# A change to a kernel

A Trainium2 kernel in raw Bass. Each change is traced through the code before it is run; then its result is given, and at the end why.

## The inputs

From the reference program:

~~~python
D_MODEL = 1024
BATCH = 1
SEQ = 1024
DEPTH = 1
DEC_BATCH = 8
DEC_SEQ = 1
PAST_LEN = 2048
PAGE_SIZE = 128
HEAD_DIM = 64
GLA_HEADS = 4
GLA_LOWRANK = 16
GLA_TAU = 16.0
GLA_CHUNK = 64
NSA_HEADS = 8
NSA_KV_HEADS = 2
NSA_GROUP = NSA_HEADS // NSA_KV_HEADS
CMP_BLOCK = 32
CMP_STRIDE = 16
CMP_HIDDEN = 64
SEL_BLOCK = 64
SEL_RATIO = SEL_BLOCK // CMP_STRIDE
SEL_TOPK = 16
WINDOW = 512
NSA_QBLOCK = 128
FORCE_SCORE = 1.0e4
MLSTM_HEADS = 4
MLSTM_CHUNK = 64
CONV_WIDTH = 4
D_FF = 4 * D_MODEL
EPS = 1e-6
GLA_W = GLA_HEADS * HEAD_DIM
NSA_W = NSA_HEADS * HEAD_DIM
KV_W = NSA_KV_HEADS * HEAD_DIM
MLSTM_W = MLSTM_HEADS * HEAD_DIM
MIX_W = GLA_W + NSA_W + MLSTM_W
IN_SPLITS = (GLA_W, GLA_W, GLA_W, GLA_W, GLA_LOWRANK,
             NSA_W, KV_W, KV_W, KV_W, KV_W, KV_W, KV_W, 3 * NSA_HEADS,
             MLSTM_W, MLSTM_W, MLSTM_HEADS, MLSTM_HEADS, MLSTM_W)
IN_W = sum(IN_SPLITS)
kernel_name = 'hybrid_gla_nsa_mlstm_step'
~~~

The reference program's inputs, by name, type and shape:

~~~text
x_prompt: float32 [1, 1024, 1024]
x_sample: float32 [8, 1, 1024]
cache_nsa_kv: float32 [1, 160, 128, 4, 2, 64]
cache_nsa_win: float32 [1, 8, 512, 2, 2, 64]
state_gla: float32 [1, 8, 4, 64, 64]
state_mlstm_c: float32 [1, 8, 4, 64, 64]
state_mlstm_n: float32 [1, 8, 4, 64]
state_mlstm_m: float32 [1, 8, 4]
state_mlstm_conv: float32 [1, 8, 3, 256]
page_table: int32 [8, 16]
norm1_g: float32 [1, 1024]
w_in: float32 [1, 1024, 3120]
gla_a_w: float32 [1, 16, 256]
gla_a_b: float32 [1, 256]
gla_norm_g: float32 [1, 64]
nsa_qk_g: float32 [1, 4, 64]
nsa_gate_b: float32 [1, 24]
cmp_pe: float32 [1, 2, 32, 64]
cmp_w1: float32 [1, 2, 32, 64, 64]
cmp_b1: float32 [1, 2, 64]
cmp_w2: float32 [1, 2, 64, 64]
cmp_b2: float32 [1, 2, 64]
ml_conv_w: float32 [1, 4, 256]
ml_conv_b: float32 [1, 256]
ml_wq: float32 [1, 4, 64, 64]
ml_wk: float32 [1, 4, 64, 64]
ml_gate_b: float32 [1, 2, 4]
ml_norm_g: float32 [1, 64]
ml_skip: float32 [1, 256]
w_out: float32 [1, 1024, 1024]
norm2_g: float32 [1, 1024]
w_up: float32 [1, 1024, 4096]
w_down: float32 [1, 4096, 1024]
~~~

## The kernel

This version passes the check below. Parts that the changes do not touch are left out, as marked.

~~~python
import concourse.bass as bass
from concourse import mybir
from contextlib import ExitStack
F32 = mybir.dt.float32
F32R = mybir.dt.float32r
U32 = mybir.dt.uint32
I32 = mybir.dt.int32
ACT = mybir.ActivationFunctionType
ALU = mybir.AluOpType
AX = mybir.AxisListType
ds = bass.ds
P = 128
D = 1024
T = 1024
NS = 8
TT = T + NS
NT = 3
TC = TT // NT
KD = D // P
TQ = T // P
# ... lines 21 to 27 left out
def semaphores(nc, ctx, stage):
# ... lines 29 to 33 left out
    def sem(name):
        held.append(nc.alloc_semaphore(f"{stage}_{name}"))
        return held[-1]
# ... lines 37 to 42 left out
        last = nc.tensor.matmul(out, wL, mH, start=False, stop=(k == n - 1))
# ... lines 44 to 49 left out
NB = T // 16 - 1
# ... lines 51 to 57 left out
def project_and_prepare(nc, io, keep):
# ... lines 59 to 63 left out
    ident, ones, eps, hold = keep["ident"], keep["ones"], keep["eps"], keep["hold"]
    nat, gnat = keep["rows_nat"], keep["gates_nat"]
# ... lines 66 to 72 left out
    cols = [slice(third * TC, (third + 1) * TC) for third in range(NT)]
    with ExitStack() as ctx:
        sb = lambda n, s, d=F32: ctx.enter_context(nc.sbuf_tensor(n, s, d))
        sem = semaphores(nc, ctx, "project")
# ... lines 77 to 108 left out
        L = [ctx.enter_context(nc.psum_tensor(f"pl{i}", [P, 512], F32)) for i in range(3)]
# ... lines 110 to 132 left out
        with nc.Block() as block:
# ... lines 134 to 280 left out
            def _(pe):
# ... lines 282 to 510 left out
            def _(act):
# ... lines 512 to 582 left out
                def roots(n):
                    for third in range(NT):
                        act.wait_ge(ssq_done, 3 * n + third + 1)
                        nc.scalar.activation(qt[:, n % 2, cols[third]], L[third][:, 0:TC], ACT.Sqrt,
                                             scale=1.0 / HD, bias=eps[:, :]).then_inc(rt_ready, 1)
# ... lines 588 to 606 left out
                nc.scalar.activation(ngs, zb[32:56, 0, :], ACT.Sigmoid, bias=ngb[:, :]).then_inc(gates_ready, 1)
# ... lines 608 to 622 left out
                nc.scalar.activation(t4, t4, ACT.Ln, bias=1.0).then_inc(ls_ln, 1)
# ... lines 624 to 627 left out
                nc.scalar.activation(gnat[0:NS, 8, :], naturals[0:NS, 192:216], ACT.Copy).then_inc(n_copied, 1)
                act.wait_ge(em_ready, 1)
                nc.scalar.activation(R[64:68, :], fc, ACT.Exp).then_inc(rows_ready, 1)
                nc.scalar.activation(R[96:100, :], mm[:, 1:1 + T], ACT.Exp, scale=-1.0).then_inc(rows_ready, 1)
# ... lines 632 to 647 left out
                for slot in range(2):
                    act.wait_ge(hid_ready, slot + 1)
                    nc.scalar.activation(sg[:, slot, :, 0:NB], hid[:, slot, :, 0:NB], ACT.Sigmoid,
                                         bias=cbias[:, slot:slot + 1]).then_inc(act_sig, 1)
# ... lines 652 to 656 left out
                kv = L[2][0:64, 0:2 * NB].rearrange("p (h n) -> p h n", h=2)
                nc.scalar.activation(kcmp[:, :, 0:NB], kv, ACT.Identity, bias=b2[:, 0:1]).then_inc(kc_copied, 1)
                nc.scalar.activation(ksq[:, :, 0:NB], kv, ACT.Square, bias=b2[:, 0:1]).then_inc(kc_copied, 1)
# ... lines 660 to 663 left out
                nc.scalar.activation(krt[:, :, 0:NB], L[1][0:64, 0:2 * NB].rearrange("p (h n) -> p h n", h=2), ACT.Sqrt,
                                     scale=1.0 / HD, bias=eps[0:64, :]).then_inc(krt_ready, 1)
# ... lines 666 to 715 left out
            def _(dve):
# ... lines 717 to 724 left out
                def gained(t):
# ... lines 726 to 729 left out
                    nc.vector.tensor_tensor(hc[:, t % 2, :, 0:n], xTr[t % 7][:, :, 0:n],
                                            g1[:, :].unsqueeze(2).broadcast_to([P, KD, n]), ALU.mult).then_inc(hc_ready, 1)
                def low_rows(t):
                    n = P if t < TQ else NS
                    dve.wait_ge(hH_ready, t + 1)
                    nc.vector.tensor_tensor(hL[:, :, t * P:t * P + n], hc[:, t % 2, :, 0:n], hH[:, :, t * P:t * P + n].bitcast(F32),
                                            ALU.subtract).then_inc(hL_ready, 1)
                    dve.wait_ge(rms_ready, t + 1)
                    nc.vector.reciprocal(rstd[:, t * P:t * P + n], rstd[:, t * P:t * P + n]).then_inc(rstd_ready, 1)
                def low_weights(s):
                    dve.wait_ge(wH_ready, s + 1)
                    nc.vector.tensor_tensor(winL[:, s % 2, :, :], raw[:, :, :], winH[:, s % 2, :, :].bitcast(F32), ALU.subtract).then_inc(wL_ready, 1)
                def scale_z(s, third):
# ... lines 743 to 747 left out
                    nc.vector.tensor_tensor(dst, Z[n % 3][:, 0:TC], rstd[:, cols[third]], ALU.mult).then_inc(z_copied, 1)
# ... lines 749 to 770 left out
                def gate_sums():
                    nc.vector.tensor_tensor_scan(fc, resets[0:4, :, :].rearrange("p i t -> p (i t)"), gf, 0.0, ALU.mult, ALU.add)
                    nc.vector.drain()
                    nc.vector.tensor_tensor(R[0:4, :], fc, mm[:, 1:1 + T], ALU.subtract).then_inc(rows_ready, 1)
                    nc.vector.tensor_tensor(R[32:36, :], gi, fc, ALU.subtract).then_inc(rows_ready, 1)
# ... lines 776 to 778 left out
                    nc.vector.tensor_tensor(fc.rearrange("p (i t) -> p i t", t=CH), fc.rearrange("p (i t) -> p i t", t=CH),
                                            mm[:, 0:T].rearrange("p (i t) -> p i t", t=CH)[:, :, 0:1].broadcast_to([4, NCH, CH]),
# ... lines 781 to 804 left out
                def normal(n, s, third):
                    gain = g4[:, 0:1] if n >= 2 else g4[:, 2:3] if n == 0 else g4[:, 3:4]
                    dve.wait_ge(rt_ready, 3 * n + third + 1)
                    nc.vector.reciprocal(qt[:, n % 2, cols[third]], qt[:, n % 2, cols[third]])
                    nc.vector.drain()
                    last = nc.vector.scalar_tensor_tensor(out=zb[:, ring(s), cols[third]], in0=zb[:, ring(s), cols[third]], scalar=gain,
                                                          in1=qt[:, n % 2, cols[third]], op0=ALU.mult, op1=ALU.mult)
# ... lines 812 to 901 left out
                nc.vector.reciprocal(krt[:, :, 0:NB], krt[:, :, 0:NB])
# ... lines 903 to 955 left out
BIG = 1e30
FULL, WIN, CMP = 1, 2, 0
# ... lines 958 to 1002 stand in the diff
def load_decode(sp, io, at, loaded):
    q2, ksn, kwn, v_new, gates, gbias, pages = (at[k] for k in ("q2", "ksn", "kwn", "v_new", "gates", "gbias", "pages"))
    for p in range(NPAGE):
        sp.dma_start(pages[p * 8:p * 8 + 8, :], io["page_table"][:, p:p + 1].rearrange("s a -> a s").broadcast_to([8, NS])).then_inc(loaded, 16)
    for h in range(2):
        rows = slice(h * 64, h * 64 + 64)
# ... lines 1009 to 1018 left out
def attend_prompt(nc, io, keep, at_dec):
    ident, nat, gnat, kcmp, vcmp, oT = (keep[k] for k in ("ident", "rows_nat", "gates_nat", "kcmpT", "vcmp", "nsaT"))
    sched = Schedule()
    NU = len(sched.units)
    with ExitStack() as ctx:
        sb = lambda n, s, d=F32: ctx.enter_context(nc.sbuf_tensor(n, s, d))
        sem = semaphores(nc, ctx, "attend")
        kHL, kLH = sb("kHL", [P, 4, T], F32R), sb("kLH", [P, 4, T], F32R)
# ... lines 1027 to 1033 stand in the diff
        free2 = keep["hs"][:, :, :, :].rearrange("p i h e -> p (i h e)")
        ptT = [free2[:, n * 4 * P:(n + 1) * 4 * P] for n in range(4)]
# ... lines 1036 to 1059 stand in the diff
                nc.gpsimd.memset(masks_at[:, :, :], 0.0).then_inc(masks, 1)
                pool.wait_ge(masks, 1)
                nc.gpsimd.affine_select(out=diag, in_=diag, compare_op=ALU.is_ge, fill=-BIG,
                                        base=0, pattern=[[-1, P]], channel_multiplier=1)
                nc.gpsimd.affine_select(out=edge, in_=edge, compare_op=ALU.is_gt, fill=-BIG,
                                        base=0, pattern=[[1, P]], channel_multiplier=-1)
                nc.gpsimd.affine_select(out=cmask, in_=cmask, compare_op=ALU.is_ge, fill=-BIG,
# ... lines 1067 to 1072 stand in the diff
                    for at in (0, 64):
                        sp.dma_start(qraw[i % 2][at:at + 64, :, :],
                                     io["qkT"][0:4 * P, i * P:(i + 1) * P].rearrange("(h d) t -> d h t", d=64)).then_inc(q_in[i % 2], 16)
                keys = io["qkT"][4 * P:6 * P, 0:T].rearrange("(n d) t -> d n t", d=64)
                for part, cols in enumerate((slice(0, 2 * P), slice(2 * P, T))):
                    for at in (0, 64):
# ... lines 1079 to 1085 stand in the diff
            @block.tensor
            def _(pe):
# ... lines 1088 to 1099 stand in the diff
                        nc.tensor.matmul(bank[:, 0:4 * P], ident_r[:, :], cmask_r[:, i, :].unsqueeze(1).broadcast_to([P, 4, P]),
                                         start=True, stop=False)
                        for h in range(4):
                            q = qS[:, i % 2, kv * 4 + h, :]
                            nc.tensor.matmul(bank[:, h * P:(h + 1) * P], q, cHL[:, kv, :], start=False, stop=False)
# ... lines 1105 to 1127 stand in the diff
                    if kind != CMP and n == first + 1:
                        pe.wait_ge(scaled, sched.scaled_at[u + 1])
                    if n >= 2:
                        by_act, by_dve = sched.copied(n - 1)
                        pe.wait_ge(copied_a if n % 2 == 0 else copied_v, by_act if n % 2 == 0 else by_dve)
                    bank = PT[n % 2]
                    if kind == CMP:
                        for at, h in enumerate((0, 2, 1, 3)):
# ... lines 1136 to 1150 stand in the diff
                    src = ptT[n % 4]
                    halves = (slice(0, 64), slice(64, P))
                    if kind == CMP:
                        if tile_of(u) >= 2:
                            pe.wait_ge(o_used, tile_of(u) - 1)
                        for g in range(2):
# ... lines 1157 to 1168 stand in the diff
                    score(s)
                behind = []
                for u in range(NU):
                    groups, steps = sched.spread(u)
                    for k, n in enumerate(groups):
                        for s in steps[k]:
                            score(s)
                        turn(n)
                        behind.append(n)
# ... lines 1178 to 1180 left out
                    for s in steps[len(groups)]:
# ... lines 1182 to 1185 left out
            def _(act):
                def high_keys(part):
                    sets, cols = chunks[part]
                    act.wait_ge(k_in[min(part, 1)], 32)
                    nc.scalar.activation(kHL[:, sets, cols], kraw[:, sets, cols], ACT.Copy)
                    nc.scalar.activation(kLH[:, sets, cols], kraw[:, sets, cols], ACT.Copy).then_inc(k_high, 1)
# ... lines 1192 to 1195 left out
                for mask_r, mask in ((diag_r, diag), (edge_r, edge), (ident_r, ident[:, :])):
                    nc.scalar.activation(mask_r[:, :], mask, ACT.Copy)
                nc.scalar.activation(cmask_r[:, :, :], cmask, ACT.Copy).then_inc(masks_r, 1)
                act.wait_ge(masks_r, 1)
# ... lines 1200 to 1216 stand in the diff
                        last.then_inc(p_ready, 1)
# ... lines 1218 to 1226 stand in the diff
                    if n >= 4:
                        act.wait_ge(pv_done, n - 3)
                    w = 4 * P if kind == CMP else 2 * len(pair) * P
# ... lines 1230 to 1250 stand in the diff
                            exponentials(s)
                        if n % 2 == 0:
                            copy_turned(n)
                        if n - 4 in ends:
# ... lines 1255 to 1261 stand in the diff
            def _(dve):
# ... lines 1263 to 1285 stand in the diff
                        nc.vector.reduce_max(mx[:, :], bank[:, 0:4 * P].rearrange("p (h c) -> p h c", h=4), AX.X)
# ... lines 1287 to 1296 stand in the diff
                        nc.vector.tensor_scalar(crs[:, t % 2, :], cden[:, t % 2, :], 1e-30, None, ALU.max)
                        nc.vector.drain()
                        nc.vector.reciprocal(crs[:, t % 2, :], crs[:, t % 2, :])
                        nc.vector.drain()
                        for h in range(4):
                            gate = (kv * 4 + h) * 3 + CMP
                            last = nc.vector.tensor_scalar(pc[t % 2][:, h, :], pc[t % 2][:, h, :], crs[:, t % 2, h:h + 1],
# ... lines 1304 to 1318 stand in the diff
                    dve.wait_ge(pt_done, n + 1)
                    if n >= 4:
                        dve.wait_ge(pv_done, n - 3)
                    w = 4 * P if kind == CMP else 2 * len(pair) * P
                    nc.vector.tensor_copy(ptT[n % 4][:, 0:w], PT[n % 2][:, 0:w]).then_inc(copied_v, 1)
                ready = []
                def take_step(s):
                    row_max(s)
                    if ready:
# ... lines 1328 to 1342 stand in the diff
                    for k, n in enumerate(groups):
                        for s in steps[k]:
                            take_step(s)
                        if n % 2:
# ... lines 1347 to 1354 stand in the diff
NBD = NG16 - 1
WIN_ROWS = 512
NL = 7
KEND, QIN = 7, 8
def gla_and_gather(nc, io, keep, at):
    ident, vnat, decay, onat = (keep[k] for k in ("ident", "v_nat", "decay", "onat"))
    q2, gbias, qbd, q64, gates, rows_of, of_rows, pages, sTa, hid = (
        at[k] for k in ("q2", "gbias", "qbd", "q64", "gates", "rows_of", "of_rows", "pages", "sTa", "hid"))
    zT = io["zT"]
    cache = io["cache_nsa_kv"].rearrange("l n (g r) k h d -> (l n g) (r k h d)", r=8)
    with ExitStack() as ctx:
        sb = lambda n, s, d=F32: ctx.enter_context(nc.sbuf_tensor(n, s, d))
        sem = semaphores(nc, ctx, "gla")
# ... lines 1368 to 1378 left out
        kv = [rows[:, half, :].rearrange("p (r k h d) -> p r k h d", r=8, k=4, h=2) for half in range(2)]
# ... lines 1380 to 1392 left out
        def copies(s, n):
            own = by_act if n in by_act else by_dve
            return len(own) * s + own.index(n) + 1
# ... lines 1396 to 1406 left out
        with nc.Block() as block:
            @block.sync
            def _(sp):
# ... lines 1410 to 1416 left out
                for s in range(NS):
# ... lines 1418 to 1420 left out
                    for half in range(2):
                        sp.wait_ge(gathered[half], 16 * (s + 1))
                        sp.dma_start(io["vS"][s, :, half * 8:half * 8 + 8, :].rearrange("p r (h d) -> p r h d", h=2),
                                     kv[half][:, :, 3, :, :]).then_inc(v_stored[half], 16)
                sp.wait_ge(g_updated, NCH)
                for h in range(4):
                    rws, cols = slice((h % 2) * 64, (h % 2) * 64 + 64), slice((h % 2) * 64, (h % 2) * 64 + 64)
                    sp.dma_start(io["out6"][0, 0, h, :, :], G[rws, h // 2, cols]).then_inc(states_out, 16)
# ... lines 1429 to 1432 left out
            def _(pool):
# ... lines 1434 to 1447 left out
                def keys(c):
# ... lines 1449 to 1452 left out
                    nc.gpsimd.tensor_tensor(kd[c % 2][:, :, :, :], zq[:, c % 2, 2:4, :].unsqueeze(2).broadcast_to([P, HP, 8, P]),
# ... lines 1454 to 1489 left out
                keys(0)
                for c in range(NCH - 1):
                    gather(c + 1, 0)
                    keys(c + 1)
                    gather(c + 1, 1)
            @block.tensor
            def _(pe):
                def fill(s, n):
# ... lines 1498 to 1503 left out
                    for u in range(4):
                        token = kv[half][:, (f % 2) * 4 + u, f // 2, :, :].rearrange("p h d -> p (h d)")
                        last = nc.tensor.transpose(TP[n % 2][:, u * P:(u + 1) * P], token, ident[:, :])
                    last.then_inc(f_done, 1)
                def use(s, n):
                    half, f = n // 6, n % 6
                    pe.wait_ge(copied_a if n in by_act else copied_v, copies(s, n))
                    if f < 4:
# ... lines 1512 to 1516 left out
                        for u in range(4):
                            r = half * 8 + (f % 2) * 4 + u
                            for h in range(2):
                                rws = slice(h * 64, h * 64 + 64)
# ... lines 1521 to 1589 left out
            def _(act):
# ... lines 1591 to 1606 left out
                def decays(c):
                    nc.scalar.drain()
                    nc.scalar.activation(dd[c % 2][:, :, :, :], dd[c % 2][:, :, :, :], ACT.Exp, scale=-1.0 / 16.0).then_inc(factors, 1)
# ... lines 1610 to 1628 left out
            def _(dve):
# ... lines 1630 to 1686 left out
                def add_hidden(s):
                    dve.wait_ge(hid_copied, s + 1)
                    for h in range(2):
                        own = hid[h * 64:h * 64 + 64, :, s, 0:NBD]
# ... lines 1691 to 1720 left out
STEP_AT = 2112
GATE_AT = 16512
def place_steps(sb, keep):
    hold = keep["hold"]
    wide = lambda n: hold[:, STEP_AT + n * HP * NS * 65:STEP_AT + (n + 1) * HP * NS * 65].rearrange("p (k s e) -> p k s e", k=HP, s=NS)
# ... lines 1726 to 1734 left out
def load_steps(sp, io, at, loads):
# ... lines 1736 to 1741 left out
    for h in range(4):
# ... lines 1743 to 1745 left out
        sp.dma_start(at["vb"][rws, hp, :, 0:64], zS[:, GV + h * 64:GV + h * 64 + 64].unsqueeze(0).broadcast_to([64, NS, 64])).then_inc(loads, 16)
        sp.dma_start(at["vm"][rws, hp, :, 0:64], zS[:, MV + h * 64:MV + h * 64 + 64].unsqueeze(0).broadcast_to([64, NS, 64])).then_inc(loads, 16)
        sp.dma_start(at["Cs"][rws, hp, :, 64:65], io["state_mlstm_n"][0, :, h, :].rearrange("s (d a) -> d s a", a=1)).then_inc(loads, 16)
        sp.dma_start(at["m0"][rws, hp, :], io["state_mlstm_m"][0, :, h:h + 1].rearrange("s a -> a s").broadcast_to([64, NS])).then_inc(loads, 16)
# ... lines 1750 to 1755 left out
def constants_of_steps(nc, pool, keep, at, laid):
    ident, w2, cbias, b2 = keep["ident"], keep["w2"], keep["cbias"], keep["b2"]
# ... lines 1758 to 1782 left out
        last = nc.gpsimd.tensor_copy(b2k[rws, :], b2[:, 0:1])
# ... lines 1784 to 1791 left out
def mlstm_prompt(nc, io, keep, at):
    ident, vnat, mqk, mknat, R, RN, hs = (keep[k] for k in ("ident", "v_nat", "mqk", "mk_nat", "rows", "rows_cols", "hs"))
    with ExitStack() as ctx:
        sb = lambda n, s, d=F32: ctx.enter_context(nc.sbuf_tensor(n, s, d))
        sem = semaphores(nc, ctx, "mlstm")
        sel4, sel127 = sb("sel4", [4, 4, P]), sb("sel127", [P, P])
        maskT, maskT_r, ident_r = sb("maskT", [P, 4, P]), sb("maskT_r", [P, 4, P], F32R), sb("ident_m", [P, P], F32R)
# ... lines 1799 to 1805 left out
        pb = ctx.enter_context(nc.psum_tensor("pbm", [P, 1024], F32))
        pa, pn, pd, pc = (ctx.enter_context(nc.psum_tensor(n, [P, 512], F32)) for n in ("pam", "pnm", "pdm", "pcm"))
        pair = pb[:, :].rearrange("p (b x) -> p b x", b=2)[:, :, 0:2 * P].rearrange("p b (k t) -> p b k t", k=2)
        setup, masks_r, wc_done, wc_ready, pw_done, w_ready, st_done, p_ready, kw_ready = (
# ... lines 1810 to 1812 left out
        with nc.Block() as block:
            @block.sync
            def _(sp):
                load_steps(sp, io, at, step_in)
                sp.wait_ge(c_updated, NCH)
                for h in range(4):
                    rws, col = slice((h % 2) * 64, (h % 2) * 64 + 64), (h % 2) * 65
# ... lines 1820 to 1825 left out
            def _(pool):
# ... lines 1827 to 1841 left out
            def _(pe):
# ... lines 1843 to 1884 left out
            def _(act):
# ... lines 1886 to 1900 left out
            def _(dve):
# ... lines 1902 to 1913 left out
                for c in range(NCH):
# ... lines 1915 to 1918 left out
                    for h in range(4):
                        rws, col = slice((h % 2) * 64, (h % 2) * 64 + 64), (h % 2) * 65
# ... lines 1921 to 1932 left out
def decode_steps(nc, io, keep, at):
    ident, eps, ones, mixS, mqd, dcd = (keep[k] for k in ("ident", "eps", "ones", "mixS", "mqk_dec", "decay_dec"))
    onat, hs, RN, uact = (keep[k] for k in ("onat", "hs", "rows_cols", "uact"))
# ... lines 1936 to 1938 left out
        at[n] for n in ("win", "qp", "own8", "pick64", "oN", "q64", "kwn", "v_new", "gates", "rows_of", "of_rows"))
    with ExitStack() as ctx:
        sb = lambda n, s, d=F32: ctx.enter_context(nc.sbuf_tensor(n, s, d))
        sem = semaphores(nc, ctx, "step")
        kv = sb("kvd", [P, HP, NS, 65])
# ... lines 1944 to 1950 left out
        own = sb("ownw", [P, 8, 64])
        o4 = sb("o4w", [P, 64])
        t16, sn, mx, den, en, vrep = (sb("t16", [NR, 16]), sb("snw", [NR, 1]), sb("mxw", [NR, 1]), sb("denw", [NR, 1]),
# ... lines 1954 to 1958 left out
        SC, SM, PT, AV, RG, RM = (ctx.enter_context(nc.psum_tensor(n, [P, 512], F32)) for n in ("psc", "psm", "ppt", "pav", "prg", "prm"))
        zeroed, kt_done, copied_v, copied_a, sc_done, new_done, mx_ready, p_ready, pt_done, pt_copied, av_done, reduced, nat_done = (
# ... lines 1961 to 1967 left out
        heads = lambda bank, n: bank[0:64, n * 32:n * 32 + 32].rearrange("p (a k s) -> p a k s", a=2, k=2)
        with nc.Block() as block:
            @block.gpsimd
            def _(pool):
# ... lines 1972 to 1982 left out
            def _(sp):
# ... lines 1984 to 1998 left out
            def _(pe):
# ... lines 2000 to 2200 left out
    ident, eps, ones, g4, b2, mixS = (keep[k] for k in ("ident", "eps", "ones", "g4", "b2", "mixS"))
    qp, ip, own8, pick64, oN, w2d, cb, b2k = (at[n] for n in ("qp", "ip", "own8", "pick64", "oN", "w2d", "cb", "b2k"))
    q64, gates, rows_of, of_rows, ksn, v_new, sTa, hid = (
        at[k] for k in ("q64", "gates", "rows_of", "of_rows", "ksn", "v_new", "sTa", "hid"))
    with ExitStack() as ctx:
        sb = lambda n, s, d=F32: ctx.enter_context(nc.sbuf_tensor(n, s, d))
        sem = semaphores(nc, ctx, "blocks")
# ... lines 2208 to 2225 left out
        t16, sn, mx, den, den4, en = (sb("t16d", [NR, 16]), sb("snd", [NR, 1]), sb("mxd", [NR, 1]), sb("dend", [NR, 1]),
                                      sb("den4", [NR, 4]), sb("end", [NR, 1]))
# ... lines 2228 to 2230 left out
        own, ownc, o4, oc = sb("ownd", [P, 8, 64]), sb("ownc", [NR, 8, 64]), sb("o4d", [P, 64]), sb("ocd", [NR, 64])
# ... lines 2232 to 2238 left out
        grp_done, pick_ready, pen_done, s_pen, s_exp, en_ready, pt_done, pt_copied, cav_done, av_done, reduced, nat_done, o_ready, fin_done, earl = (
            sem(n) for n in ("grp_done", "pick_ready", "pen_done", "s_pen", "s_exp", "en_ready", "bpt_done", "bpt_copied", "cav_done", "bav_done",
                             "breduced", "bnat_done", "o_ready", "fin_done", "earl"))
# ... lines 2242 to 2499 left out
    ident, eps, ones, uact, onat, nsaT, hs, mixS, pool_flat = (
        keep[k] for k in ("ident", "eps", "ones", "uact", "onat", "nsaT", "hs", "mixS", "onat_flat"))
# ... lines 2502 to 2506 left out
    cols = [slice(third * TC, (third + 1) * TC) for third in range(NT)]
    with ExitStack() as ctx:
        sb = lambda n, s, d=F32: ctx.enter_context(nc.sbuf_tensor(n, s, d))
        sem = semaphores(nc, ctx, "mixer")
# ... lines 2511 to 2957 left out
        sb = lambda n, s, d=F32: ctx.enter_context(nc.sbuf_tensor(n, s, d))
        keep = {"ident": sb("ident", [P, P]), "eps": sb("eps", [P, 1]), "ones": sb("ones", [P, P])}
# ... lines 2960 to 2979 left out
            keep["hs"] = sb("hs", [P, NCH, 4, 65])
# ... lines 2981 to 3020 left out
~~~

## The check

Each version is built for the chip and then run in the instruction-level simulator with its race detector on. The run must end, and the outputs must be finite and agree with the reference within bounds. A version can fail by a data race, a semaphore race, a deadlock, NaN or inf, wrong values, a read of memory that it has not written, or a refusal by the build. The simulator fills memory that was never written with NaN and refuses most reads of bytes that still belong to an earlier tile.

## Change 1, to the kernel above

~~~diff
--- before.py
+++ after.py
@@ -958,45 +958,57 @@
 FIRST_TILE = lambda i, branch: 0 if branch == FULL else max(0, i - 4)
 TILES = lambda i, branch: i + 1 if branch == FULL else min(i + 1, 5)
 HEAD_TILES = TQ + 5
+FOUR = 3
 class Schedule:
     def __init__(self):
-        self.units = [(i, kv, j) for i in range(TQ) for kv in range(2) for j in range(2)]
+        self.units, self.first_unit, self.tile_units = [], [], [0]
+        for i in range(TQ):
+            self.first_unit.append(len(self.units))
+            for kv in range(2):
+                self.units += [(i, kv, heads) for heads in (((0, 1, 2, 3),) if i < FOUR else ((0, 1), (2, 3)))]
+                self.tile_units.append(len(self.units))
         self.steps, self.groups = [], []
         self.step_at, self.group_at, self.scaled_at = [0], [0], [0]
         self.freed, self.bank = [], []
         last_user = [-1] * 4
         ring = 0
-        for u, (i, kv, j) in enumerate(self.units):
-            heads = (2 * j, 2 * j + 1)
-            steps = [(u, CMP, None)] if j == 0 else []
-            steps += [(u, branch, g) for g in range(2) for branch in (FULL, WIN)]
-            for u_, branch, g in steps:
-                wide = 1 if branch == CMP else -(-TILES(i, branch) // 4)
+        for u, (i, kv, heads) in enumerate(self.units):
+            steps = [(u, CMP, heads)] if heads[0] == 0 else []
+            together = max(1, 4 // (i + 1)) if len(heads) == 4 else 1
+            for n in range(0, len(heads), together):
+                steps += [(u, branch, heads[n:n + together]) for branch in (FULL, WIN)]
+            for step in steps:
+                wide = 1 if step[1] == CMP else -(-TILES(i, step[1]) * len(step[2]) // 4)
                 if wide == 2:
                     ring += ring % 2
                 ring %= 4
                 self.bank.append(ring)
                 self.freed.append(max(last_user[ring:ring + wide]) + 1)
                 last_user[ring:ring + wide] = [len(self.steps)] * wide
-                self.steps.append((u, branch, g))
+                self.steps.append(step)
                 ring = (ring + wide) % 4
             tiles_of = [(b, c) for b in (FULL, WIN) for c in range(TILES(i, b))]
-            groups = [(CMP, None)] if j == 0 else []
-            groups += [(FULL, tiles_of[n:n + 2]) for n in range(0, len(tiles_of), 2)]
-            self.groups += [(u, kind, pair) for kind, pair in groups]
+            pairs = 4 // len(heads)
+            self.groups += [(u, CMP, None)] if heads[0] == 0 else []
+            self.groups += [(u, FULL, tiles_of[n:n + pairs]) for n in range(0, len(tiles_of), pairs)]
             self.step_at.append(len(self.steps))
             self.group_at.append(len(self.groups))
             self.scaled_at.append(self.scaled_at[-1] + len([s for s in steps if s[1] != FULL]))
+        self.tile_end = [self.group_at[u] for u in self.tile_units]
         self.by_act = [sum(1 for g in range(n) if g % 2 == 0) for n in range(len(self.groups) + 1)]
     def copied(self, n):
         return self.by_act[n], n - self.by_act[n]
+    def first_of_query(self, u):
+        i = self.units[u][0]
+        return self.first_unit[i] == u
     def spread(self, u):
         n = len(self.units)
         steps = range(self.step_at[u + 1], self.step_at[u + 2]) if u + 1 < n else range(0)
         groups = range(self.group_at[u], self.group_at[u + 1])
         out = [[] for _ in range(len(groups) + 1)]
         for k, s in enumerate(steps):
-            out[min(len(groups), max(0, k - 1) * len(groups) // max(1, len(steps)))].append(s)
+            place = max(0, k - 3) if self.units[u + 1][0] < 4 else max(0, k - 1) * len(groups) // max(1, len(steps))
+            out[min(len(groups), place)].append(s)
         return groups, out
 NPAGE = 16
 DEC_LOADS = 6 + 4 * NS + NPAGE
@@ -1027,7 +1039,7 @@
         cHL, cLH, craw = sb("cHL", [P, 2, P], F32R), sb("cLH", [P, 2, P], F32R), keep["onat"][:, 6, :].rearrange("p (h c) -> p h c", h=4)[:, 0:2, :]
         diag_r, edge_r, ident_r, cmask_r = (sb("diag_r", [P, P], F32R), sb("edge_r", [P, P], F32R), sb("ident_r", [P, P], F32R),
                                             sb("cmask_r", [P, TQ, P], F32R))
-        pm = sb("pm", [P, 2, 2, HEAD_TILES * P])
+        pm = sb("pm", [P, 2, 2 * HEAD_TILES * P])
         free = keep["onat"][:, :, :].rearrange("p i d -> p (i d)")
         qraw = [free[:, n * 8 * P:(n + 1) * 8 * P].rearrange("p (h t) -> p h t", h=8) for n in range(2)]
         pc = [free[:, (16 + n * 4) * P:(20 + n * 4) * P].rearrange("p (h c) -> p h c", h=4) for n in range(2)]
@@ -1036,24 +1048,28 @@
         qS = sb("qS", [P, 2, 8, P], F32R)
         kraw = oT
         chunks = [(slice(0, 4), slice(0, 2 * P))] + [(slice(n, n + 1), slice(2 * P, T)) for n in range(4)]
-        masks_at = pm[:, 0, 1, 0:10 * P].rearrange("p (i c) -> p i c", c=P)
+        masks_at = pm[:, 0, HEAD_TILES * P:(HEAD_TILES + 10) * P].rearrange("p (i c) -> p i c", c=P)
         diag, edge, cmask = masks_at[:, 0, :], masks_at[:, 1, :], masks_at[:, 2:10, :]
         nm, mx = sb("nm", [P, 4, 4]), sb("mx", [P, 4])
-        den, rs = sb("den", [P, 2, 2, 2]), sb("rs", [P, 2, 2, 2])
+        den, rs = sb("den", [P, 2, 4, 2]), sb("rs", [P, 2, 4, 2])
         cden, crs = sb("cden", [P, 2, 4]), sb("crs", [P, 2, 4])
         S = ctx.enter_context(nc.psum_tensor("pS", [P, 4 * 512], F32))
         PT = [ctx.enter_context(nc.psum_tensor(f"pT{i}", [P, 512], F32)) for i in range(2)]
         O = [ctx.enter_context(nc.psum_tensor(f"pO{i}", [P, 512], F32)) for i in range(2)]
-        q_in, q_high, q_split = [sem(f"q_in{i}") for i in range(2)], sem("q_high"), sem("q_split")
-        k_in, k_high, k_split = [sem(f"k_in{i}") for i in range(2)], sem("k_high"), sem("k_split")
+        q_in, q_high, q_first, q_split = [sem(f"q_in{i}") for i in range(2)], sem("q_high"), sem("q_first"), sem("q_split")
+        k_in, k_high, k_first, k_split = [sem(f"k_in{i}") for i in range(2)], sem("k_high"), sem("k_first"), sem("k_split")
         dec_in = sem("dec_in")
         c_in, c_high, c_split, masks, masks_r = sem("c_in"), sem("c_high"), sem("c_split"), sem("masks"), sem("masks_r")
         s_done, nm_ready, p_ready, scaled, pt_done, copied_a, copied_v, pv_done, o_used = (
             sem("s_done"), sem("nm_ready"), sem("p_ready"), sem("scaled"), sem("pt_done"), sem("copied_a"), sem("copied_v"),
             sem("pv_done"), sem("o_used"))
+        upper, lower = slice(0, 64), slice(64, P)
         def tile_of(u):
-            i, kv, j = sched.units[u]
+            i, kv, heads = sched.units[u]
             return 2 * i + kv
+        def weights_at(u, h, branch, c=0):
+            i, kv, heads = sched.units[u]
+            return ((h - heads[0]) * (TILES(i, FULL) + TILES(i, WIN)) + (0 if branch == FULL else TILES(i, FULL)) + c) * P
         with nc.Block() as block:
             @block.gpsimd
             def _(pool):
@@ -1067,6 +1083,21 @@
                                         base=-31, pattern=[[P, TQ], [-16, P]], channel_multiplier=1)
                 nc.gpsimd.drain()
                 nc.gpsimd.memset(cmask[:, :, NB:P], -BIG).then_inc(masks, 1)
+                def low_query(i):
+                    pool.wait_ge(q_high, i + 1)
+                    nc.gpsimd.tensor_tensor(qS[lower, i % 2, :, :], qraw[i % 2][lower, :, :], qS[lower, i % 2, :, :].bitcast(F32),
+                                            ALU.subtract).then_inc(q_split, 1)
+                def low_keys(part):
+                    sets, cols = chunks[part]
+                    pool.wait_ge(k_high, part + 1)
+                    nc.gpsimd.tensor_tensor(kHL[lower, sets, cols], kraw[lower, sets, cols], kHL[lower, sets, cols].bitcast(F32), ALU.subtract)
+                    nc.gpsimd.tensor_tensor(kLH[upper, sets, cols], kraw[upper, sets, cols], kLH[upper, sets, cols].bitcast(F32),
+                                            ALU.subtract).then_inc(k_split, 1)
+                low_query(1)
+                for part in range(1, len(chunks)):
+                    low_keys(part)
+                for i in range(2, TQ):
+                    low_query(i)
             @block.sync
             def _(sp):
                 def load_q(i):
@@ -1079,7 +1110,10 @@
                         sp.dma_start(kraw[at:at + 64, :, cols], keys[:, :, cols]).then_inc(k_in[part], 16)
                     load_q(part)
                 for i in range(2, TQ):
-                    sp.wait_ge(q_split, i - 1)
+                    if i == 2:
+                        sp.wait_ge(q_first, 1)
+                    else:
+                        sp.wait_ge(q_split, i - 2)
                     load_q(i)
                 load_decode(sp, io, at_dec, dec_in)
                 sp.wait_ge(dec_in, 16 * DEC_LOADS)
@@ -1088,12 +1122,17 @@
                 pe.wait_ge(masks_r, 1)
                 pe.wait_ge(c_split, 1)
                 def score(s):
-                    u, branch, g = sched.steps[s]
-                    i, kv, j = sched.units[u]
+                    u, branch, heads = sched.steps[s]
+                    i, kv, _ = sched.units[u]
                     bank = S[:, sched.bank[s] * 512:]
-                    if s == sched.step_at[u] and kv == 0 and j == 0:
-                        pe.wait_ge(q_split, i + 1)
-                        pe.wait_ge(k_split, 1 if i < 2 else len(chunks))
+                    if s == sched.step_at[u] and sched.first_of_query(u):
+                        if i == 0:
+                            pe.wait_ge(q_first, 1)
+                            pe.wait_ge(k_first, 1)
+                        else:
+                            pe.wait_ge(q_split, i)
+                        if i == 2:
+                            pe.wait_ge(k_split, len(chunks) - 1)
                     if sched.freed[s]:
                         pe.wait_ge(p_ready, sched.freed[s])
                     if branch == CMP:
@@ -1105,23 +1144,34 @@
                             last = nc.tensor.matmul(bank[:, h * P:(h + 1) * P], q, cLH[:, kv, :], start=False, stop=h == 3)
                         last.then_inc(s_done, 1)
                         return
-                    q = qS[:, i % 2, kv * 4 + 2 * j + g, :]
                     nk, k0 = TILES(i, branch), FIRST_TILE(i, branch)
                     keys = kv if branch == FULL else kv + 2
-                    for b in range(0, nk, 4):
-                        m = min(4, nk - b)
-                        cut = [(c, mask) for c, mask in ((nk - 1, diag_r), (0 if branch == WIN and i >= 4 else -1, edge_r))
-                               if b <= c < b + m]
-                        out, at = bank[:, b * P:(b + m) * P], slice((k0 + b) * P, (k0 + b + m) * P)
-                        nc.tensor.matmul(out, q, kHL[:, keys, at], start=True, stop=False)
-                        last = nc.tensor.matmul(out, q, kLH[:, keys, at], start=False, stop=not cut)
-                        for n, (c, mask) in enumerate(cut):
-                            last = nc.tensor.matmul(bank[:, c * P:(c + 1) * P], ident_r[:, :], mask[:, :],
-                                                    start=False, stop=n == len(cut) - 1)
+                    if i == 0:
+                        nc.tensor.matmul(bank[:, 0:len(heads) * P], ident_r[:, :], diag_r[:, :].unsqueeze(1).broadcast_to([P, len(heads), P]),
+                                         start=True, stop=False)
+                        for h in heads:
+                            q, out = qS[:, 0, kv * 4 + h, :], bank[:, h * P:(h + 1) * P]
+                            nc.tensor.matmul(out, q, kHL[:, keys, 0:P], start=False, stop=False)
+                            last = nc.tensor.matmul(out, q, kLH[:, keys, 0:P], start=False, stop=h == heads[-1])
+                        last.then_inc(s_done, 1)
+                        return
+                    for at_head, h in enumerate(heads):
+                        q = qS[:, i % 2, kv * 4 + h, :]
+                        mine = bank[:, at_head * nk * P:]
+                        for b in range(0, nk, 4):
+                            m = min(4, nk - b)
+                            cut = [(c, mask) for c, mask in ((nk - 1, diag_r), (0 if branch == WIN and i >= 4 else -1, edge_r))
+                                   if b <= c < b + m]
+                            out, at = mine[:, b * P:(b + m) * P], slice((k0 + b) * P, (k0 + b + m) * P)
+                            nc.tensor.matmul(out, q, kHL[:, keys, at], start=True, stop=False)
+                            last = nc.tensor.matmul(out, q, kLH[:, keys, at], start=False, stop=not cut)
+                            for n, (c, mask) in enumerate(cut):
+                                last = nc.tensor.matmul(mine[:, c * P:(c + 1) * P], ident_r[:, :], mask[:, :],
+                                                        start=False, stop=n == len(cut) - 1)
                     last.then_inc(s_done, 1)
                 def turn(n):
                     u, kind, pair = sched.groups[n]
-                    i, kv, j = sched.units[u]
+                    i, kv, heads = sched.units[u]
                     first = sched.group_at[u]
                     if n == first:
                         pe.wait_ge(scaled, sched.scaled_at[u] + 1 if kind == CMP else sched.scaled_at[u + 1])
@@ -1136,15 +1186,15 @@
                             last = nc.tensor.transpose(bank[:, at * P:(at + 1) * P], pc[tile_of(u) % 2][:, h, :], ident[:, :])
                     else:
                         at = 0
-                        for g in range(2):
+                        for h in (heads if len(heads) == 2 else (0, 2, 1, 3)):
                             for branch, c in pair:
-                                col = c if branch == FULL else TILES(i, FULL) + c
-                                last = nc.tensor.transpose(bank[:, at * P:(at + 1) * P], pm[:, u % 2, g, col * P:(col + 1) * P], ident[:, :])
+                                col = weights_at(u, h, branch, c)
+                                last = nc.tensor.transpose(bank[:, at * P:(at + 1) * P], pm[:, u % 2, col:col + P], ident[:, :])
                                 at += 1
                     last.then_inc(pt_done, 1)
                 def weigh(n):
                     u, kind, pair = sched.groups[n]
-                    i, kv, j = sched.units[u]
+                    i, kv, heads = sched.units[u]
                     by_act, by_dve = sched.copied(n + 1)
                     pe.wait_ge(copied_a if n % 2 == 0 else copied_v, by_act if n % 2 == 0 else by_dve)
                     bank = O[tile_of(u) % 2]
@@ -1157,12 +1207,14 @@
                             last = nc.tensor.matmul(bank[halves[g], 0:2 * P], vcmp[:, kv, :], src[:, g * 2 * P:(g + 1) * 2 * P],
                                                     start=True, stop=False)
                     else:
-                        end = j == 1 and n == sched.group_at[u + 1] - 1
+                        end = n == sched.tile_end[tile_of(u) + 1] - 1
+                        wide = len(heads) // 2
+                        cols = slice(heads[0] // 2 * P, (heads[0] // 2 + wide) * P)
                         for k, (branch, c) in enumerate(pair):
                             v = nat[:, FIRST_TILE(i, branch) + c, (384 if branch == FULL else 640) + kv * 64:][:, 0:64]
                             for g in range(2):
-                                at = g * len(pair) + k
-                                last = nc.tensor.matmul(bank[halves[g], j * P:(j + 1) * P], v, src[:, at * P:(at + 1) * P],
+                                at = g * max(wide, len(pair)) + k
+                                last = nc.tensor.matmul(bank[halves[g], cols], v, src[:, at * P:(at + wide) * P],
                                                         start=False, stop=end and k == len(pair) - 1)
                     last.then_inc(pv_done, 1)
                 for s in range(sched.step_at[0], sched.step_at[1]):
@@ -1200,17 +1252,17 @@
                 def high_query(i):
                     act.wait_ge(q_in[i % 2], 32 * (i // 2 + 1))
                     if i >= 2:
-                        act.wait_ge(s_done, sched.step_at[4 * (i - 1)])
+                        act.wait_ge(s_done, sched.step_at[sched.first_unit[i - 1]])
                     nc.scalar.activation(qS[:, i % 2, :, :], qraw[i % 2], ACT.Copy).then_inc(q_high, 1)
                 def exponentials(s):
-                    u, branch, g = sched.steps[s]
-                    i, kv, j = sched.units[u]
+                    u, branch, heads = sched.steps[s]
+                    i, kv, _ = sched.units[u]
                     act.wait_ge(nm_ready, s + 1)
                     bank = S[:, sched.bank[s] * 512:]
                     if branch == CMP:
                         t = tile_of(u)
                         if t >= 2:
-                            act.wait_ge(pt_done, sched.group_at[u - 4] + 1)
+                            act.wait_ge(pt_done, sched.tile_end[t - 2] + 1)
                         for h in range(4):
                             last = nc.scalar.activation(pc[t % 2][:, h, :], bank[:, h * P:(h + 1) * P], ACT.Exp, bias=nm[:, s % 4, h:h + 1],
                                                         accum_out=cden[:, t % 2, h:h + 1])
@@ -1218,9 +1270,12 @@
                         return
                     if u >= 2:
                         act.wait_ge(pt_done, sched.group_at[u - 1])
-                    w, at = TILES(i, branch) * P, 0 if branch == FULL else TILES(i, FULL) * P
-                    nc.scalar.activation(pm[:, u % 2, g, at:at + w], bank[:, 0:w], ACT.Exp, bias=nm[:, s % 4, 0:1],
-                                         accum_out=den[:, u % 2, g, branch - 1:branch]).then_inc(p_ready, 1)
+                    w = TILES(i, branch) * P
+                    for k, h in enumerate(heads):
+                        at = weights_at(u, h, branch)
+                        last = nc.scalar.activation(pm[:, u % 2, at:at + w], bank[:, k * w:(k + 1) * w], ACT.Exp, bias=nm[:, s % 4, k:k + 1],
+                                                    accum_out=den[:, u % 2, h % 4, branch - 1:branch])
+                    last.then_inc(p_ready, 1)
                 def copy_turned(n):
                     u, kind, pair = sched.groups[n]
                     act.wait_ge(pt_done, n + 1)
@@ -1230,21 +1285,24 @@
                     nc.scalar.activation(ptT[n % 4][:, 0:w], PT[n % 2][:, 0:w], ACT.Copy).then_inc(copied_a, 1)
                 def copy_out(t):
                     i, kv = t // 2, t % 2
-                    if t < 5:
-                        act.wait_ge(k_split, 1 if t < 4 else len(chunks))
-                    act.wait_ge(pv_done, sched.group_at[2 * t + 2])
+                    if t == 0:
+                        act.wait_ge(k_first, 1)
+                    if t == 4:
+                        act.wait_ge(k_split, len(chunks) - 1)
+                    act.wait_ge(pv_done, sched.tile_end[t + 1])
                     nc.scalar.activation(oT[:, kv * 2:kv * 2 + 2, i * P:(i + 1) * P],
                                          O[t % 2][:, 0:2 * P].rearrange("p (j t) -> p j t", j=2), ACT.Copy).then_inc(o_used, 1)
-                ends = {sched.group_at[2 * t + 2] - 1: t for t in range(2 * TQ - 1)}
+                ends = {sched.tile_end[t + 1] - 1: t for t in range(2 * TQ - 1)}
                 high_query(0)
                 high_keys(0)
                 for s in range(sched.step_at[0], sched.step_at[1]):
                     exponentials(s)
                 high_query(1)
                 for u in range(NU):
-                    if 1 <= u <= 4:
-                        high_keys(u)
-                    i, kv, j = sched.units[u]
+                    if u < 2:
+                        high_keys(2 * u + 1)
+                        high_keys(2 * u + 2)
+                    i = sched.units[u][0]
                     groups, steps = sched.spread(u)
                     for k, n in enumerate(groups):
                         for s in steps[k]:
@@ -1255,7 +1313,7 @@
                             copy_out(ends[n - 4])
                     for s in steps[len(groups)]:
                         exponentials(s)
-                    if kv == 0 and j == 1 and 1 <= i < TQ - 1:
+                    if sched.first_of_query(u) and 1 <= i < TQ - 1:
                         high_query(i + 1)
                 copy_out(2 * TQ - 1)
             @block.vector
@@ -1263,23 +1321,22 @@
                 for at in (0, 64):
                     last = nc.vector.tensor_copy(craw[at:at + 64, :, :], kcmp[:, :, :])
                 last.then_inc(c_in, 1)
-                upper, lower = slice(0, 64), slice(64, P)
-                def low_keys(part):
-                    sets, cols = chunks[part]
-                    dve.wait_ge(k_high, part + 1)
+                def low_first_keys():
+                    sets, cols = chunks[0]
+                    dve.wait_ge(k_high, 1)
                     nc.vector.tensor_tensor(kHL[lower, sets, cols], kraw[lower, sets, cols], kHL[lower, sets, cols].bitcast(F32), ALU.subtract)
                     nc.vector.tensor_tensor(kLH[upper, sets, cols], kraw[upper, sets, cols], kLH[upper, sets, cols].bitcast(F32),
-                                            ALU.subtract).then_inc(k_split, 1)
+                                            ALU.subtract).then_inc(k_first, 1)
                 dve.wait_ge(c_high, 1)
                 nc.vector.tensor_tensor(cHL[lower, :, :], craw[lower, :, :], cHL[lower, :, :].bitcast(F32), ALU.subtract)
                 nc.vector.tensor_tensor(cLH[upper, :, :], craw[upper, :, :], cLH[upper, :, :].bitcast(F32), ALU.subtract).then_inc(c_split, 1)
-                def low_query(i):
-                    dve.wait_ge(q_high, i + 1)
-                    nc.vector.tensor_tensor(qS[lower, i % 2, :, :], qraw[i % 2][lower, :, :], qS[lower, i % 2, :, :].bitcast(F32),
-                                            ALU.subtract).then_inc(q_split, 1)
+                def low_first_query():
+                    dve.wait_ge(q_high, 1)
+                    nc.vector.tensor_tensor(qS[lower, 0, :, :], qraw[0][lower, :, :], qS[lower, 0, :, :].bitcast(F32),
+                                            ALU.subtract).then_inc(q_first, 1)
                 def row_max(s):
-                    u, branch, g = sched.steps[s]
-                    i, kv, j = sched.units[u]
+                    u, branch, heads = sched.steps[s]
+                    i, kv, _ = sched.units[u]
                     dve.wait_ge(s_done, s + 1)
                     bank = S[:, sched.bank[s] * 512:]
                     if branch == CMP:
@@ -1287,10 +1344,12 @@
                         nc.vector.drain()
                         nc.vector.tensor_scalar(nm[:, s % 4, :], mx[:, :], -1e20, -1.0, ALU.max, ALU.mult).then_inc(nm_ready, 1)
                         return
-                    nc.vector.reduce_max(nm[:, s % 4, 0:1], bank[:, 0:TILES(i, branch) * P], AX.X, negate=True).then_inc(nm_ready, 1)
+                    n = len(heads)
+                    nc.vector.reduce_max(nm[:, s % 4, 0:n], bank[:, 0:n * TILES(i, branch) * P].rearrange("p (h c) -> p h c", h=n),
+                                         AX.X, negate=True).then_inc(nm_ready, 1)
                 def scale_head(s):
-                    u, branch, g = sched.steps[s]
-                    i, kv, j = sched.units[u]
+                    u, branch, heads = sched.steps[s]
+                    i, kv, _ = sched.units[u]
                     dve.wait_ge(p_ready, s + 1)
                     if branch == CMP:
                         t = tile_of(u)
@@ -1304,15 +1363,15 @@
                                                            gnat[:, i, gate:gate + 1], ALU.mult, ALU.mult)
                         last.then_inc(scaled, 1)
                         return
-                    nc.vector.reciprocal(rs[:, u % 2, g, :], den[:, u % 2, g, :])
+                    own = slice(heads[0], heads[-1] + 1)
+                    nc.vector.reciprocal(rs[:, u % 2, own, :], den[:, u % 2, own, :])
                     nc.vector.drain()
-                    at = 0
-                    for b in (FULL, WIN):
-                        w = TILES(i, b) * P
-                        gate = (kv * 4 + 2 * j + g) * 3 + b
-                        last = nc.vector.tensor_scalar(pm[:, u % 2, g, at:at + w], pm[:, u % 2, g, at:at + w], rs[:, u % 2, g, b - 1:b],
-                                                       gnat[:, i, gate:gate + 1], ALU.mult, ALU.mult)
-                        at += w
+                    for h in heads:
+                        for b in (FULL, WIN):
+                            at, w = weights_at(u, h, b), TILES(i, b) * P
+                            gate = (kv * 4 + h) * 3 + b
+                            last = nc.vector.tensor_scalar(pm[:, u % 2, at:at + w], pm[:, u % 2, at:at + w], rs[:, u % 2, h, b - 1:b],
+                                                           gnat[:, i, gate:gate + 1], ALU.mult, ALU.mult)
                     last.then_inc(scaled, 1)
                 def copy_turned(n):
                     u, kind, pair = sched.groups[n]
@@ -1328,15 +1387,11 @@
                         scale_head(ready.pop(0))
                     if sched.steps[s][1] != FULL:
                         ready.append(s)
-                low_query(0)
-                low_keys(0)
+                low_first_query()
+                low_first_keys()
                 for s in range(sched.step_at[0], sched.step_at[1]):
                     take_step(s)
-                low_query(1)
                 for u in range(NU):
-                    if 1 <= u <= 4:
-                        low_keys(u)
-                    i, kv, j = sched.units[u]
                     groups, steps = sched.spread(u)
                     while ready:
                         scale_head(ready.pop(0))
@@ -1347,8 +1402,6 @@
                             copy_turned(n)
                     for s in steps[len(groups)]:
                         take_step(s)
-                    if kv == 0 and j == 1 and 1 <= i < TQ - 1:
-                        low_query(i + 1)
 NR = 8 * NS
 L = 2048
 NG16 = L // 16
~~~

### Trace

1. The diff, hunk by hunk.
 - `Schedule`: query tiles below `FOUR = 3` get one unit of four heads, later tiles two units of two. Steps carry head tuples, groups take `pairs = 4 // len(heads)` tiles, and `tile_end`, `first_of_query` and a new `place` appear.
 - `pm` becomes `[P, 2, 26*P]`; `masks_at` is re-addressed; `den`/`rs` become `[P, 2, 4, 2]`; semaphores `q_first` and `k_first` and the helper `weights_at` are new.
 - Pool takes `low_query` and `low_keys`; SP's waits before `load_q` change.
 - PE: `score`, `turn` and `weigh` handle head tuples.
 - ACT: `high_query`, `exponentials`, `copy_out` and the placement of `high_keys` change.
 - DVE: first splits, `row_max` and `scale_head` change; the other splits leave.

2. Sizes of `pm`. Per head `TILES(i, FULL) + TILES(i, WIN)` tiles are used: i=0 gives 2×4 = 8, i=1 gives 4×4 = 16, i=2 gives 6×4 = 24, i=3 gives 8×2 = 16, i=7 gives 13×2 = 26. All fit 26. `masks_at` starts at tile 13 of half 0, the same bytes as the old `pm[:, 0, 1, ...]`. ACT copies the masks and executes `act.wait_ge(masks_r, 1)` before its own exponentials write there.

3. Score banks. For i=0, `together` is 4 and `wide` is 1; for i=1, `together` is 2 and 2×2 tiles fill one bank; for i=2, `together` is 1 with 3 tiles. Does the second head's `start=True` at i=1 damage the first? The Trainium skill's PSUM page says `first_mm` clears bits over the bank and not data, and head 0's group, diagonal mask included, is finished by then. Its scores stand. Steps for i<4 number 6+10+18+18 = 52, all one bank wide, so the ring returns to 0 before i=4.

4. Ring of `nm`. `row_max(s)` writes slot `s % 4` after `s_done`, and `score(s)` waited on `p_ready >= freed[s]`. With single banks `freed[s]` is s-3, so step s-4 has been read by ACT. From i=4 the two-bank steps make the wait stricter. Safe.

5. Query and key splits. SP loads query 2 after `q_first` 1 and query i≥3 after `q_split` i-2, which counts Pool's splits of queries 1 to i-2; query i-2 is the previous holder of `qraw[i % 2]`. PE waits `q_split >= i` for i≥1. Pool's order is query 1, key parts 1 to 4, then queries 2 to 7; ACT produces `high_query(1)`, then the key parts at u=0 and u=1, then later queries. No cycle shows. All operands are in SBUF, legal for GpSimd.

6. `copy_out` overwrites `kraw = oT`. Tiles t=0 to 3 lie in columns 0:256, covered by `k_first`; t=4 waits for `k_split` 4, i.e. parts 1 to 4. Each such count implies the matching `k_high`, so both ACT's and the splitter's reads are over.

7. Scaling. `scaled` rises once per CMP step and once per WIN step, matching `scaled_at`. For u=0 it is 2: CMP, then the four-head WIN step, whose `scale_head` covers `own = slice(0, 4)`. Reuse of `den` and `pm` halves is held by `pt_done >= group_at[u - 1]` in `exponentials`.

8. Turned weights, unit 0 (i=0, kv=0, four heads). `tiles_of` is `[(FULL, 0), (WIN, 0)]` and `pairs` is 1, so the groups are n=0 CMP, n=1 `[(FULL, 0)]`, n=2 `[(WIN, 0)]`. In `turn(1)` the loop `for h in (heads if len(heads) == 2 else (0, 2, 1, 3))` makes four transposes, filling columns 0:4P of `PT[1]`.

9. How much of that is copied? Group 1 belongs to DVE. Its printed line, between two hunks and unaltered, is `w = 4 * P if kind == CMP else 2 * len(pair) * P`. Here `len(pair)` is 1, so w = 2P = 256 columns. `nc.vector.tensor_copy(ptT[n % 4][:, 0:w], PT[n % 2][:, 0:w])` moves only heads 0 and 2. ACT's `copy_turned` has the same unaltered `w`; the hunk line numbers (old 1227–1229, new 1282–1284) show no edit. Group 2 therefore also moves 2P only.

10. What does `weigh(1)` read? `wide = len(heads) // 2` is 2, `at = g * max(wide, len(pair)) + k` gives 0 for g=0 and 2 for g=1, and the operand is `src[:, at * P:(at + wide) * P]`. For g=1 that is columns 2P:4P of `ptT[1]`, where heads 1 and 3 should be. No copy put them there. The result is added to `O[0][64:128, 0:2P]`.

11. Is the old width right anywhere in the new grouping? With two heads and two tiles, w = 4P, and one odd tile gives 2P, both matching `wide = 1`. With four heads every non-CMP group has `len(pair) == 1`, so all groups of i=0, 1, 2 lose the odd heads. Those are 384 query rows on every schedule.

12. What do the unread-for bytes hold? `ptT` is a view of `keep["hs"]`. CMP groups write a full 4P: n=0 into `ptT[0]`, n=3 into `ptT[3]`. Group 4 hence finds the leftover CMP weights of group 0 in its upper half, finite but wrong. Groups 1 and 2 find whatever `hs` held on entry. The lines that place `hs` relative to the projection stage's freed buffers are left out, so stale finite data or never-written NaN both remain possible there.

13. Could another check stop it earlier? The stale upper half of `ptT` was last written by an earlier copy that the weighing already waited for, so ordering is intact; nothing there deadlocks. The shapes agree too: `bank[halves[g], cols]` is 64×256 and the moving operand 128×256.

14. Weighing. The certain fault is the unaltered copy width against four-head groups: odd heads of the first three query tiles get foreign weights in the FULL and WIN branches. The output is forecast to end finite and wrong, with NaN from an unwritten `hs` as the main alternative, since the allocation lines are not printed.

Verdict before the run: it gives wrong values (chance of passing: 3 in 100).

### Result

The version read memory that it had not written, or went out of bounds.

~~~text
RuntimeError: Attempt to read data for sbuf tensor hs (id: 51) accessed memory that's potentially conflicting with
  - hH1 (line 75, 
~~~

## Trying a fix

Steps 9 and 10 found it: `weigh(1)` reads columns 2P:4P of `ptT[1]`, which no copy wrote. `ptT` views `hs`, the tensor named with id 51; the conflicting `hH1` likely is the earlier owner of those bytes. Line 75 belongs to `hH1`, where the message is cut.

~~~diff
--- before.py
+++ after.py
@@ -1282,5 +1282,5 @@
                     if n >= 4:
                         act.wait_ge(pv_done, n - 3)
-                    w = 4 * P if kind == CMP else 2 * len(pair) * P
+                    w = 4 * P if kind == CMP else len(sched.units[u][2]) * len(pair) * P
                     nc.scalar.activation(ptT[n % 4][:, 0:w], PT[n % 2][:, 0:w], ACT.Copy).then_inc(copied_a, 1)
                 def copy_out(t):
@@ -1379,5 +1379,5 @@
                     if n >= 4:
                         dve.wait_ge(pv_done, n - 3)
-                    w = 4 * P if kind == CMP else 2 * len(pair) * P
+                    w = 4 * P if kind == CMP else len(sched.units[u][2]) * len(pair) * P
                     nc.vector.tensor_copy(ptT[n % 4][:, 0:w], PT[n % 2][:, 0:w]).then_inc(copied_v, 1)
                 ready = []
~~~

The width becomes heads times tiles: 4 × 1 × P for four-head groups, 2 × 2 × P or 2 × 1 × P for the others, which equals what `turn` fills and `weigh` reads. It never exceeds one 512-column bank or one `ptT` slot, and no semaphore count moves. The remaining risk is a second fault hidden until now, in the Pool splits or the new step placement; the recounted waits show none. Chance of passing: 84 in 100.

The patched version passed the check.

The run confirms that the copy width was the only fault the check finds; the patched version was not run on a chip. The patch cures it, adds no wait and gives up no part of the change. No run tested either hunk alone, so the need for each rests on the code: ACT copies even groups, DVE odd ones. That `hH1` owned the bytes earlier stays a guess at left-out lines.

## Why change 1 failed

The deciding rule comes from the check: it refuses most reads of bytes that still belong to an earlier tile. Before the change these lines were safe because each unit had two heads, so the fixed factor 2 in the width was exact. The message prints no instruction; `weigh(1)` is likely, as the first such read.

A chip would be harmed: by the code, the matmul would weigh V with foreign bytes for the odd heads.

The trace in hindsight. Steps 8 to 11 found the cause; the choice of outcome in step 14 failed. Step 12 noted that groups 1 and 2 find "whatever `hs` held on entry", but offered only "stale finite data or never-written NaN". The check's own text adds a third case, the refusal of bytes that still belong to an earlier tile.

Step 14 ranked wrong values first without asking which event comes first. `weigh(1)` precedes any full-width write to `ptT[1]`, since the first 4P copies go to `ptT[0]` (n=0) and `ptT[3]` (n=3). No printed line writes those bytes earlier in this stage, so a refusal would come before any comparison of outputs. Step 13 looked for earlier stops only in ordering and shapes, and its account of a stale upper half left by an earlier copy fits group 4, not groups 1 and 2.

To carry over. When a regrouping changes how many blocks a producer fills and a consumer reads, recompute every copy width between them. If a copy falls short, ask whether the first read meets bytes not yet written under that name, before forecasting wrong values.
